# A change to a kernel

A Trainium2 kernel in Tile. Each change is traced through the code before it is run; then its result is given, and at the end why.

## The inputs

From the reference program:

~~~python
D_MODEL = 1024
BATCH = 1
SEQ = 1024
DEPTH = 2
PLE_DIM = 256
SB_HEADS = 8
SB_HEAD_DIM = 64
SB_WIDTH = SB_HEADS * SB_HEAD_DIM
RW_HEADS = 8
RW_HEAD_DIM = 64
RW_WIDTH = RW_HEADS * RW_HEAD_DIM
RW_DECAY_LORA = 64
RW_AAA_LORA = 64
RW_GATE_LORA = 160
RW_GN_EPS = 64e-5
RW_IN = 3 * RW_WIDTH + RW_DECAY_LORA + RW_AAA_LORA + RW_GATE_LORA
HYB_IN = 3 * SB_WIDTH + RW_IN
HYB_OUT = SB_WIDTH + RW_WIDTH
MLA_HEADS = 16
MLA_NOPE = 64
MLA_ROPE = 32
MLA_V = 64
MLA_Q_RANK = 384
MLA_KV_RANK = 256
MLA_DOWN = MLA_Q_RANK + MLA_KV_RANK + MLA_ROPE
ROPE_THETA = 10000.0
FFN_DIM = 2816
CONV_WIDTH = 3
Q_BLOCK = 128
NORM_EPS = 1e-6
N_EVEN = (DEPTH + 1) // 2
N_ODD = DEPTH // 2
kernel_name = "hybrid_sb_rwkv7_mla_convglu"
F32 = jnp.float32
~~~

The reference program's inputs, by name, type and shape:

~~~text
x: float32 [1, 1024, 1024]
p: float32 [2, 1, 1024, 256]
positions: int32 [1, 1024]
attn_norm: float32 [2, 1024]
ffn_norm: float32 [2, 1024]
ffn_w_in: float32 [2, 1024, 5632]
ffn_conv_w: float32 [2, 3, 2816]
ffn_conv_b: float32 [2, 2816]
ffn_w_out: float32 [2, 2816, 1024]
ple_w_proj: float32 [2, 256, 1024]
ple_norm: float32 [2, 1024]
ple_gate_norm: float32 [2, 1024]
ple_w_gate: float32 [2, 1024, 1024]
hyb_w_in: float32 [1, 1024, 3360]
hyb_w_out: float32 [1, 1024, 1024]
rw_mu: float32 [1, 1824]
rw_w0: float32 [1, 512]
rw_w2: float32 [1, 64, 512]
rw_a0: float32 [1, 512]
rw_a2: float32 [1, 64, 512]
rw_g2: float32 [1, 160, 512]
rw_k_k: float32 [1, 512]
rw_k_a: float32 [1, 512]
rw_r_k: float32 [1, 8, 64]
rw_ln_w: float32 [1, 512]
rw_ln_b: float32 [1, 512]
mla_w_down: float32 [1, 1024, 672]
mla_q_norm: float32 [1, 384]
mla_kv_norm: float32 [1, 256]
mla_w_uq: float32 [1, 384, 1536]
mla_w_ukv: float32 [1, 256, 2048]
mla_w_o: float32 [1, 1024, 1024]
final_norm: float32 [1024]
~~~

## The kernel

This version passes the check below. Parts that the changes do not touch are left out, as marked.

~~~python
from contextlib import ExitStack
import numpy as np
import concourse.bacc as bacc
import concourse.bass as bass
import concourse.tile as tile
from concourse import mybir
from concourse.bass_utils import run_bass_kernel_spmd
from concourse.masks import make_identity
F32 = mybir.dt.float32
R = mybir.dt.float32r
I32 = mybir.dt.int32
BF = mybir.dt.bfloat16
AF = mybir.ActivationFunctionType
OP = mybir.AluOpType
AX = mybir.AxisListType
PSUM = bass.MemoryType.PSUM
P = 128
S = 1024
D = 1024
KD = D // P
BW = 512
NBLK = S // BW
FFN = 2816
NFT = FFN // P
NORM_EPS = 1e-6
GN_EPS = 64e-5
HEADS = 8
PAIRS = HEADS // 2
CH = 64
NCH = S // CH
LEAD = 0.8
AHEAD = 2
WAIT = 3
SB_COST = PAIRS * KD * (KD + 1) // 2
DECAY_C = float(np.exp(-0.5))
MLA_H = 16
QR = 384
KVR = 256
ROPE_HALF = 16
MLA_SCALE = 1.0 / float(np.sqrt(96.0))
COLS = {}
def _col_layout():
    at = 0
    for name, n in (
        ("attn_norm0", 8), ("attn_norm1", 8), ("ffn_norm0", 8), ("ffn_norm1", 8),
        ("ple_norm0", 8), ("ple_norm1", 8), ("ple_gate_norm0", 8), ("ple_gate_norm1", 8),
        ("final_norm", 8),
        ("conv_b0", NFT), ("conv_b1", NFT),
        ("conv_w00", NFT), ("conv_w01", NFT), ("conv_w02", NFT),
        ("conv_w10", NFT), ("conv_w11", NFT), ("conv_w12", NFT),
        ("mu_r", 4), ("mu_k", 4), ("mu_v", 4), ("mu_l", 1), ("mu_g", 2),
        ("w0", 4), ("a0", 4), ("k_k", 4), ("k_a", 4), ("r_k", 4), ("ln_w", 8), ("ln_b", 4),
        ("q_norm", 3), ("kv_norm", 2), ("inv_freq", 1), ("rope_sign", 1),
    ):
        COLS[name] = (at, n)
        at += n
    return at
NCOLS = _col_layout()
class Trunk:
    def __init__(self, ctx, tc, t):
        self.ctx, self.tc, self.nc, self.t = ctx, tc, tc.nc, t
    def constants(self):
        nc, tc = self.nc, self.tc
        cp = self.ctx.enter_context(tc.tile_pool(name="const", bufs=1))
        self.cols = cp.tile([P, NCOLS], F32, name="cols")
        nc.sync.dma_start(out=self.cols, in_=self.t["cols"])
        self.ident = cp.tile([P, P], F32, name="ident")
        make_identity(nc, self.ident)
        self.ones = cp.tile([P, P], F32, name="ones")
        nc.vector.memset(self.ones, 1.0)
        self.eps = cp.tile([P, 2], F32, name="eps")
        nc.vector.memset(self.eps[:, 0:1], NORM_EPS)
        nc.vector.memset(self.eps[:, 1:2], GN_EPS)
        self.identb = cp.tile([P, P], BF, name="identb")
        nc.vector.tensor_copy(out=self.identb, in_=self.ident)
        self.causal, self.before = [cp.tile([P, P], BF, name=n) for n in ("causal", "before")]
        for m, sign, cmp in ((self.causal, 1, OP.is_ge), (self.before, -1, OP.is_gt)):
            nc.vector.memset(m, 0.0)
            nc.gpsimd.affine_select(out=m, in_=m, pattern=[[sign, P]], base=0, channel_multiplier=-sign, compare_op=cmp, fill=-1e30)
    def col(self, name, i=0):
        at, n = COLS[name]
        return self.cols[:, at + i:at + i + 1]
    def sumsq_step(self, pool, acc, src, first):
        nc = self.nc
        if first:
            nc.scalar.activation(out=acc, in_=src, func=AF.Square)
        else:
            sq = pool.tile([P, BW], F32, name="sq", bufs=2)
            nc.scalar.activation(out=sq, in_=src, func=AF.Square)
            nc.vector.tensor_tensor(out=acc, in0=acc, in1=sq, op=OP.add)
    def rms_from(self, pool, psum, acc, n, out):
        nc = self.nc
        ps = psum.tile([P, BW], F32, name="mm")
        nc.tensor.matmul(ps, lhsT=self.ones, rhs=acc, start=True, stop=True)
        sd = pool.tile([P, BW], F32, name="sd", bufs=1)
        nc.scalar.activation(out=sd, in_=ps, func=AF.Sqrt, scale=1.0 / n, bias=self.eps[:, 0:1])
        nc.vector.reciprocal(out=out, in_=sd)
    def split(self, hi, lo, src, eng=None):
        nc = self.nc
        nc.scalar.copy(out=hi, in_=src)
        (eng or nc.gpsimd).tensor_tensor(out=lo, in0=src, in1=hi, op=OP.subtract)
    def split_scaled(self, hi, lo, src, g):
        nc = self.nc
        nc.scalar.activation(out=hi, in_=src, func=AF.Copy, scale=g)
        nc.vector.scalar_tensor_tensor(out=lo, in0=src, scalar=g, in1=hi, op0=OP.mult, op1=OP.subtract)
    def weights(self, wp, src, kt, m, tag="", rawbufs=None, bufs=None):
        nc = self.nc
        raw = wp.tile([P, kt, m], F32, name="wraw" + tag, bufs=rawbufs or self.wbufs[0])
        nc.sync.dma_start(out=raw, in_=src)
        bufs = bufs or self.wbufs[1]
        hi = wp.tile([P, kt, m], R, name="whi" + tag, bufs=bufs)
        lo = wp.tile([P, kt, m], R, name="wlo" + tag, bufs=bufs)
        self.split(hi, lo, raw)
        return hi, lo
    def mm3(self, ps, terms, first=True, last=True):
        nc = self.nc
        seq = []
        for (wh, wl), (xh, xl) in terms:
            seq += [(wh, xh), (wh, xl), (wl, xh)]
        for i, (w, x) in enumerate(seq):
            nc.tensor.matmul(ps, lhsT=w, rhs=x, start=first and i == 0, stop=last and i == len(seq) - 1)
    def linears(self, wp, pm, xs, jobs, major=False, before=None):
        ws = []
        for src, kt, m, evac in jobs:
            kp = min(kt, 4)
            ws.append([(k, kp, self.weights(wp, src[:, k:k + kp], kp, m)) for k in range(0, kt, kp)])
        blocks = [[b] for b in range(NBLK)] if major or len(jobs) > 1 else [range(NBLK)]
        for bl in blocks:
            got = []
            for (src, kt, m, evac), pieces in zip(jobs, ws):
                ps = {b: pm.tile([P, BW], F32, name="mm") for b in bl}
                for i, (k0, kp, (wh, wl)) in enumerate(pieces):
                    for b in bl:
                        xh, xl = xs[b]
                        self.mm3(ps[b][:m], [((wh[:, k], wl[:, k]), (xh[:, k0 + k], xl[:, k0 + k])) for k in range(kp)],
                                 first=i == 0, last=i == len(pieces) - 1)
                got.append((evac, ps))
            for b in bl:
                if before:
                    before(b)
                for evac, ps in got:
                    evac(b, ps[b])
    def operand(self, pool):
        return [(pool.tile([P, KD, BW], R, name="xh", bufs=NBLK), pool.tile([P, KD, BW], R, name="xl", bufs=NBLK))
                for b in range(NBLK)]
    def norm_split(self, pool, psum, h, xs, gname, row):
        accs, rb = [], []
        for b, (xh, xl) in enumerate(xs):
# ... lines 149 to 151 left out
            acc = row.tile([P, BW], F32, name="row")
# ... lines 153 to 155 left out
        def rms(b):
            rb.append(row.tile([P, BW], F32, name="row"))
            self.rms_from(pool, psum, accs[b], D, rb[b])
        return rb, rms
    def open_tail(self, ctx):
        tc = self.tc
        self.wbufs = 3, 6
        self.xp = ctx.enter_context(tc.tile_pool(name="x", bufs=NBLK))
        self.wp = ctx.enter_context(tc.tile_pool(name="w", bufs=2))
        self.sp = ctx.enter_context(tc.tile_pool(name="s", bufs=2))
        self.row = ctx.enter_context(tc.tile_pool(name="row", bufs=6))
        self.pm = ctx.enter_context(tc.tile_pool(name="mm", bufs=8, space=PSUM))
    def block_tile(self, i, dtype=F32):
        return self.mp.tile([P, BW], dtype, name="mh" if i % 2 == 0 else "ml", bufs=8)
# ... lines 170 to 176 left out
        def job(f):
            def ev(b, ps):
                bs = slice(b * BW, (b + 1) * BW)
                nc.vector.tensor_tensor(out=h[:, f, bs], in0=h[:, f, bs], in1=ps, op=OP.add)
            return t[name][f], KD, P, ev
        self.in_groups(xs, [job(f) for f in range(KD)])
    def in_groups(self, xs, jobs, head=3, tail=3, before=None):
        n = len(jobs)
        cuts = [0, head] + list(range(head + 1, n - tail + 1)) + [n]
        for a, b in zip(cuts, cuts[1:]):
            if a < b:
                self.linears(self.wp, self.pm, xs, jobs[a:b], before=None if a else before)
    def conv_glu(self, h, layer):
# ... lines 190 to 195 left out
        def gate_up(i):
            gt = sp.tile([P, 2 + S], F32, name="gt")
# ... lines 198 to 200 left out
            def gate(b, ps):
                nc.vector.tensor_tensor(out=gt[:, 2 + b * BW:2 + (b + 1) * BW], in0=ps, in1=rb[b], op=OP.mult)
            def up(b, ps):
                o = b * BW
                u = sp.tile([P, BW], F32, name="u")
                nc.vector.tensor_tensor(out=u, in0=ps, in1=rb[b], op=OP.mult)
                c0 = sp.tile([P, BW], F32, name="c0")
# ... lines 208 to 217 left out
        for c in range(NFT // group):
# ... lines 219 to 232 left out
            for b in range(NBLK):
                bs = slice(b * BW, (b + 1) * BW)
                for f in range(KD):
                    ps = pm.tile([P, BW], F32, name="mm")
# ... lines 237 to 239 left out
    def ple(self, h, layer):
        nc, t = self.nc, self.t
        wp, sp, pm = self.wp, self.sp, self.pm
        ph = [sp.tile([P, S], R, name="ph", tag="gt") for k in range(2)]
        pl = [[sp.tile([P, BW], R, name="pl", tag=("u", "c0")[k]) for b in range(NBLK)] for k in range(2)]
        for b in range(NBLK):
            bs = slice(b * BW, (b + 1) * BW)
            for k in range(2):
                praw = wp.tile([P, BW], F32, name="praw", tag="wraw", bufs=self.wbufs[0])
# ... lines 249 to 251 left out
        eacc = [self.row.tile([P, BW], F32, name="row") for b in range(NBLK)]
        for f in range(KD):
            wh, wl = self.weights(wp, t["ple_w_proj"][layer, f], 2, P)
            for b in range(NBLK):
                bs = slice(b * BW, (b + 1) * BW)
                ps = pm.tile([P, BW], F32, name="mm")
# ... lines 258 to 263 left out
        def before(b):
            rms(b)
            eb.append(self.row.tile([P, BW], F32, name="row"))
            self.rms_from(sp, pm, eacc[b], D, eb[b])
        def job(f):
            def ev(b, ps):
                bs = slice(b * BW, (b + 1) * BW)
                g = sp.tile([P, BW], F32, name="g", tag="u")
                nc.vector.tensor_tensor(out=g, in0=ps, in1=rb[b], op=OP.mult)
                nc.scalar.activation(out=g, in_=g, func=AF.Sigmoid)
                nc.vector.scalar_tensor_tensor(out=e[f][b], in0=e[f][b], scalar=self.col(f"ple_norm{layer}", f),
                                               in1=eb[b], op0=OP.mult, op1=OP.mult)
                nc.vector.tensor_tensor(out=g, in0=g, in1=e[f][b], op=OP.mult)
                nc.vector.tensor_tensor(out=h[:, f, bs], in0=h[:, f, bs], in1=g, op=OP.add)
            return t["ple_w_gate"][layer, f], KD, P, ev
        self.in_groups(xs, [job(f) for f in range(KD)], before=before)
    def final(self, h, out):
        nc, sp = self.nc, self.sp
        for b in range(NBLK):
            bs = slice(b * BW, (b + 1) * BW)
            acc = self.row.tile([P, BW], F32, name="row")
            r = self.row.tile([P, BW], F32, name="row")
# ... lines 286 to 293 left out
    def rope_tables(self, sp, cosb, sinb, ssgn):
# ... lines 295 to 304 left out
        half_pi = sp.tile([P, 1], F32, name="half_pi", bufs=1)
        nc.vector.memset(half_pi, float(np.pi / 2))
        for b in range(NBLK):
            bs = slice(b * BW, (b + 1) * BW)
            pos = sp.tile([P, BW], I32, name="pos", tag="u")
            nc.sync.dma_start(out=pos, in_=t["positions"][0:1, bs].to_broadcast((P, BW)))
            ang = sp.tile([P, BW], F32, name="ang", tag="u")
            nc.vector.tensor_copy(out=ang, in_=pos)
            nc.vector.tensor_scalar(out=ang, in0=ang, scalar1=self.col("inv_freq"), scalar2=None, op0=OP.mult)
            k = sp.tile([P, BW], F32, name="turns", tag="c0")
# ... lines 315 to 324 left out
    def mla_front(self, ctx, h, close_h):
        nc, tc, t = self.nc, self.tc, self.t
        wp, sp, pm, row = self.wp, self.sp, self.pm, self.row
        cosb, sinb = [sp.tile([P, S], F32, name=n, tag="gt") for n in ("cosb", "sinb")]
# ... lines 329 to 333 left out
        cp = ctx.enter_context(tc.tile_pool(name="mla_c", bufs=1, side="right"))
        qn = [cp.tile([P, 3, S], R, name=f"qn{i}") for i in range(2)]
        kvn = [cp.tile([P, 2, S], R, name=f"kvn{i}") for i in range(2)]
        krope = cp.tile([P, S], R, name="krope")
        def down(c, accs, f, src):
            def ev(b, ps):
                nc.vector.tensor_tensor(out=c[f][b], in0=ps, in1=rb[b], op=OP.mult)
                self.sumsq_step(sp, accs[b], c[f][b], f == 0)
            return t["mla_w_down"][src], KD, P, ev
        lat = []
        for nt in (3, 2):
            lat.append(([[self.block_tile(b) for b in range(NBLK)] for f in range(nt)],
                        [row.tile([P, BW], F32, name="row") for b in range(NBLK)]))
        def rotated(b, ps):
            bs = slice(b * BW, (b + 1) * BW)
            kr = self.block_tile(b)
            nc.vector.tensor_tensor(out=kr[64:], in0=ps[64:], in1=rb[b][64:], op=OP.mult)
            t1 = sp.tile([P, BW], F32, name="t1", tag="u")
            t2 = sp.tile([P, BW], F32, name="t2", tag="c0")
            nc.vector.tensor_tensor(out=t1[64:96], in0=kr[64:96], in1=cosb[64:96, bs], op=OP.mult)
            nc.vector.tensor_tensor(out=t2[64:96], in0=kr[96:128], in1=ssgn[b][96:128], op=OP.mult)
            nc.vector.tensor_tensor(out=t1[64:96], in0=t1[64:96], in1=t2[64:96], op=OP.add)
            self.split(krope[64:96, bs], krope[96:128, bs], t1[64:96], eng=nc.vector)
# ... lines 357 to 359 left out
        for (c, accs), dst, gname in zip(lat, (qn, kvn), ("q_norm", "kv_norm")):
            nt = len(c)
            for b in range(NBLK):
                bs = slice(b * BW, (b + 1) * BW)
                r = row.tile([P, BW], F32, name="row")
# ... lines 365 to 370 left out
    def mla_rope(self, qn, cosb, sinb):
# ... lines 372 to 374 left out
        for g in range(2):
            ws = [self.weights(wp, t["mla_w_uq"][8 + 2 * g + j], 3, P) for j in range(2)]
            for b in range(NBLK):
                bs = slice(b * BW, (b + 1) * BW)
                pr = []
                for wh, wl in ws:
                    ps = pm.tile([P, BW], F32, name="mm")
                    self.mm3(ps, [((wh[:, k], wl[:, k]), (qn[0][:, k, bs], qn[1][:, k, bs])) for k in range(3)])
                    pr.append(ps)
                a = [sp.tile([P, BW], F32, name=f"ra{j}", tag=("u", "c0")[j % 2]) for j in range(4)]
# ... lines 385 to 397 left out
    def mla_attention(self, qn, kvn, krope, qrope):
        nc, tc, t = self.nc, self.tc, self.t
        with ExitStack() as ctx:
            cp = ctx.enter_context(tc.tile_pool(name="at_c", bufs=1))
            wp = ctx.enter_context(tc.tile_pool(name="at_w", bufs=2))
            sp = ctx.enter_context(tc.tile_pool(name="at_s", bufs=2))
            qp = ctx.enter_context(tc.tile_pool(name="at_q", bufs=4))
            vp = ctx.enter_context(tc.tile_pool(name="at_v", bufs=2))
            pm = ctx.enter_context(tc.tile_pool(name="at_p", bufs=3, space=PSUM))
            ps_ = ctx.enter_context(tc.tile_pool(name="at_ps", bufs=3, space=PSUM))
            po = ctx.enter_context(tc.tile_pool(name="at_po", bufs=2, space=PSUM))
            mask = cp.tile([P, BW], F32, name="mask")
# ... lines 410 to 412 left out
            kh = [cp.tile([P, S], R, name=f"kh{i}") for i in range(4)]
            kl = [cp.tile([P, S], R, name=f"kl{i}") for i in range(4)]
# ... lines 415 to 419 left out
            def prep(p):
                if p % 2 == 0:
                    v = vp.tile([P, KD, 4 * 64], F32, name="v")
                    wh, wl = self.weights(wp, t["mla_w_uv"][p // 2], 2, 256, tag="v", rawbufs=1, bufs=1)
                    for tt in range(KD):
                        ts = slice(tt * P, (tt + 1) * P)
                        ps = pm.tile([P, BW], F32, name="mm")
# ... lines 427 to 429 left out
                qh = [qp.tile([P, S], R, name="qh") for e in range(2)]
                ql = [qp.tile([P, S], R, name="ql") for e in range(2)]
# ... lines 432 to 435 left out
                for (w, kt, src, dh, dl) in ((t["mla_w_uk"][p], 2, kvn, [kh[i] for i in ki], [kl[i] for i in ki]),
                                             (t["mla_w_uq"][p], 3, qn, qh, ql)):
                    wh, wl = self.weights(wp, w, kt, P, tag="q", rawbufs=2, bufs=2)
                    for b in range(NBLK):
                        bs = slice(b * BW, (b + 1) * BW)
                        ps = pm.tile([P, BW], F32, name="mm")
# ... lines 442 to 446 left out
                for e in range(2):
                    mx = sp.tile([P, 8, 2], F32, name="mx")
                    nm = sp.tile([P, 8], F32, name="nm")
                    for i in range(8):
                        for c in range(i // 4 + 1):
                            n = BW if c < i // 4 else (i % 4 + 1) * P
                            ps = pm.tile([P, BW], F32, name="mm")
# ... lines 454 to 457 left out
                            else:
                                junk = sp.tile([P, BW], mybir.dt.bfloat16, name="junk", bufs=1)
# ... lines 460 to 463 left out
                    pt = pm.tile([P, BW], F32, name="mm")
                    nc.tensor.transpose(out=pt[:8, :P], in_=nm, identity=self.ident)
                    nmr = sp.tile([P, P], R, name="nmr")
# ... lines 467 to 469 left out
            def attend(p):
                qh, ql, ki = q[p]
                v = vg[p // 2]
                for b in range(NBLK):
                    nj = 4 * (b + 1)
                    op_ = po.tile([P, BW], F32, name="o")
                    acc = [sp.tile([P, BW], F32, name=f"acc{e}") for e in range(2)]
                    w0 = [None, None]
                    for j in range(nj):
# ... lines 479 to 483 left out
                        for e in range(2):
                            s = ps_.tile([P, BW], F32, name="s")
# ... lines 486 to 490 left out
                            w = sp.tile([P, BW], F32, name="w", bufs=6)
# ... lines 492 to 506 left out
                    den = pm.tile([P, BW], F32, name="mm")
                    for e in range(2):
                        nc.tensor.matmul(den[64 * e:64 * e + 64], lhsT=self.ones[:, :64], rhs=acc[e], start=True, stop=True)
                    rec = sp.tile([P, BW], F32, name="rec")
# ... lines 511 to 519 left out
    def hybrid_constants(self, ctx):
        nc, tc, t = self.nc, self.tc, self.t
        cp = ctx.enter_context(tc.tile_pool(name="hconst", bufs=1))
        self.hc = c = {}
        c["omu"] = cp.tile([P, 19], F32, name="omu")
# ... lines 525 to 528 left out
        c["block"] = cp.tile([P, P], F32, name="block")
# ... lines 530 to 532 left out
        for name, cmp in (("after", OP.is_gt), ("from", OP.is_ge)):
            c[name] = m = cp.tile([P, CH], F32, name=name)
# ... lines 535 to 538 left out
        c["rk"] = cp.tile([P, PAIRS, P], F32, name="rk")
        for p in range(PAIRS):
            nc.vector.tensor_scalar(out=c["rk"][:, p], in0=c["block"], scalar1=self.col("r_k", p), scalar2=None, op0=OP.mult)
        c["egc"] = cp.tile([P, NCH, PAIRS], F32, name="egc")
# ... lines 543 to 547 left out
    def hybrid(self, h, close_h, open_blocks):
        with ExitStack() as ctx:
            self.hybrid_constants(ctx)
            self.hybrid_in(h, close_h)
            open_blocks()
            o = [[self.block_tile(b) for b in range(NBLK)] for k in range(KD)]
            self.hybrid_mix(o)
        return o
    def hybrid_in(self, h, close_h):
        nc, tc, t, hc, hd = self.nc, self.tc, self.t, self.hc, self.hd
        with ExitStack() as ctx:
            xp = ctx.enter_context(tc.tile_pool(name="hy_x", bufs=1))
            wp = ctx.enter_context(tc.tile_pool(name="hy_w", bufs=2))
            sp = ctx.enter_context(tc.tile_pool(name="hy_s", bufs=1))
            pm = ctx.enter_context(tc.tile_pool(name="hy_p", bufs=4, space=PSUM))
            pk = ctx.enter_context(tc.tile_pool(name="hy_pk", bufs=1, space=PSUM))
            pa = ctx.enter_context(tc.tile_pool(name="hy_pa", bufs=2, space=PSUM))
            row = ctx.enter_context(tc.tile_pool(name="hy_row", bufs=4))
            self.wbufs = 2, 3
            xs = self.operand(xp)
            lora = xp.tile([P, S], F32, name="lora")
            rb, rms = self.norm_split(sp, pm, h, xs, "attn_norm0", row)
            close_h()
            hc["keep"] = xp.tile([P, BW // CH, CH], F32, name="keep")
            nc.vector.memset(hc["keep"], 1.0)
            nc.vector.memset(hc["keep"][:, :, 0:1], 0.0)
            hc["wa"] = xp.tile([P, 512], F32, name="wa")
            nc.sync.dma_start(out=hc["wa"], in_=t["rw_wa"])
            tp = ctx.enter_context(tc.tile_pool(name="hy_t", bufs=1, side="right"))
            def mixed(src, m, mu, omu, done, first=False):
                pf = sp.tile([P, 1 + S], F32, name="pf", bufs=1)
                nc.vector.memset(pf[:m, 0:1], 0.0)
                def ev(b, ps):
                    o = b * BW
                    nc.vector.tensor_tensor(out=pf[:m, 1 + o:1 + o + BW], in0=ps[:m], in1=rb[b][:m], op=OP.mult)
                    part = sp.tile([P, BW], F32, name="part", tag="sq", bufs=2)
                    nc.scalar.activation(out=part[:m], in_=pf[:m, 1 + o:1 + o + BW], func=AF.Copy, scale=omu[:m])
                    out = done(b)
                    nc.vector.scalar_tensor_tensor(out=out[:m], in0=pf[:m, o:o + BW], scalar=mu[:m], in1=part[:m],
                                                   op0=OP.mult, op1=OP.add)
                self.linears(wp, pm, xs, [(src, KD, m, ev)], first, before=rms if first else None)
            mixed(t["hyb_w_in"][0], P, self.col("mu_l"), hc["omu"][:, 12:13], lambda b: lora[:, b * BW:(b + 1) * BW], first=True)
            nc.scalar.activation(out=lora[0:64], in_=lora[0:64], func=AF.Tanh)
            def rwkv(p):
                tiles = {}
                for j, (name, off) in enumerate((("r", 0), ("k", 4), ("v", 8))):
                    got = []
                    def done(b):
                        got.append(tp.tile([P, BW], F32, name="x" + name, bufs=2 if name == "v" else 4))
                        return got[-1]
                    mixed(t["hyb_w_in"][1 + 3 * p + j], P, self.col("mu_" + name, p), hc["omu"][:, off + p:off + p + 1], done)
                    tiles[name] = got
                for b in range(NBLK):
                    self.rwkv_prepare(tp, pk, pa, lora, p, b, tiles["v"][b], tiles["r"][b], tiles["k"][b])
            def gate_in():
                got = [[], []]
                for j, m in enumerate((P, 32)):
                    w = t["hyb_w_in"][1 + 3 * PAIRS] if m == P else t["hyb_w_gl"]
                    def done(b):
                        got[j].append(tp.tile([P, BW], F32, name="xg", tag="xr", bufs=4))
                        return got[j][-1]
                    mixed(w, m, self.col("mu_g", j), hc["omu"][:, 13 + j:14 + j], done)
                raw, gh, gl, raw1 = [tp.tile([P, 512], F32 if n[0] == "r" else R, name="g2" + n, tag="xk", bufs=4)
# ... lines 611 to 615 left out
                gs = tp.tile([P, 512], R, name="g2s", tag="xv", bufs=2)
                nc.scalar.copy(out=gs[:96], in_=raw1[:96])
                nc.vector.tensor_tensor(out=gs[32:64], in0=raw1[32:64], in1=gs[32:64], op=OP.subtract)
                for b in range(NBLK):
# ... lines 620 to 622 left out
                    xh, xl = [tp.tile([P, BW], R, name="sg" + n, tag="sg", bufs=2) for n in "hl"]
                    xs1 = tp.tile([P, BW], R, name="sgs", tag="a", bufs=2)
# ... lines 625 to 628 left out
                    for p in range(PAIRS):
                        cols = slice(p * P, (p + 1) * P)
                        ps = pa.tile([P, BW], F32, name="aux")
                        self.mm3(ps, [((gh[:, cols], gl[:, cols]), (xh, xl))], last=False)
                        nc.tensor.matmul(ps, lhsT=gs[:96, cols], rhs=xs1[:96], start=False, stop=True)
                        out = tp.tile([P, BW], F32, name="gate", tag="em", bufs=2)
                        nc.scalar.copy(out=out, in_=ps)
                        nc.sync.dma_start(out=hd["gate"][p, :, b * BW:(b + 1) * BW], in_=out)
            def stick(p):
                for j, name in enumerate(("sq", "sk", "sv")):
                    def ev(b, ps):
                        bs = slice(b * BW, (b + 1) * BW)
                        st = tp.tile([P, BW], F32, name="st", bufs=2)
                        nc.vector.scalar_tensor_tensor(out=st, in0=ps, scalar=0.125 if name == "sq" else 1.0, in1=rb[b],
                                                       op0=OP.mult, op1=OP.mult)
                        if name == "sv":
                            tr = pa.tile([P, BW], F32, name="aux")
                            for i in range(4):
                                nc.tensor.transpose(out=tr[:, i * P:(i + 1) * P], in_=st[:, i * P:(i + 1) * P], identity=self.ident)
                            st = tp.tile([P, BW], F32, name="stv", tag="vs", bufs=2)
                            nc.scalar.copy(out=st, in_=tr)
                            nc.sync.dma_start(out=hd[name][p, :, bs], in_=st)
                        else:
                            hl = [tp.tile([P, BW], R, name="st" + x) for x in "hl"]
# ... lines 653 to 669 left out
    def rwkv_prepare(self, tp, pk, pa, lora, p, b, v, r, k):
        nc, hc, hd = self.nc, self.hc, self.hd
        bs = slice(b * BW, (b + 1) * BW)
        n = BW // CH
        ch = lambda x: x.rearrange("p (c t) -> p c t", t=CH)
        cols = slice(p * P, (p + 1) * P)
        def temp(name, shape=None, bufs=1):
            return tp.tile(shape or [P, BW], F32, name=name, bufs=bufs)
        tr = pa.tile([P, BW], F32, name="aux")
# ... lines 679 to 688 left out
        for i, (dst, bias) in enumerate(((sg, "w0"), (a, "a0"))):
            rows = slice(64 * i, 64 * i + 64)
            ps = pa.tile([P, BW], F32, name="aux")
# ... lines 692 to 698 left out
        nc.vector.memset(ep[:, :, 0:1], 1.0)
        nc.scalar.activation(out=ep[:, :, 1:], in_=ch(gs), func=AF.Exp, scale=-DECAY_C)
        nc.scalar.activation(out=em, in_=gs, func=AF.Exp, scale=DECAY_C)
        nc.vector.tensor_copy(out=hc["egc"][:, b * n:(b + 1) * n, p], in_=ep[:, :, CH])
# ... lines 703 to 706 left out
        ps = pa.tile([P, BW], F32, name="aux")
        nc.tensor.matmul(ps, lhsT=hc["block"], rhs=sq, start=True, stop=True)
        nc.vector.tensor_scalar(out=sq, in0=ps, scalar1=1e-24, scalar2=None, op0=OP.max)
        nc.vector.reciprocal(out=sq, in_=sq)
        nc.vector.scalar_tensor_tensor(out=sq, in0=k, scalar=kk, in1=sq, op0=OP.mult, op1=OP.mult)
        nc.vector.tensor_tensor(out=ch(ar[:, 0]), in0=ch(sq), in1=ep[:, :, 0:CH], op=OP.mult)
        nc.vector.tensor_tensor(out=ch(ar[:, 1]), in0=ch(r), in1=ep[:, :, 1:], op=OP.mult)
        nc.vector.scalar_tensor_tensor(out=sg, in0=k, scalar=kk, in1=a, op0=OP.mult, op1=OP.mult)
        for e, rows in enumerate((slice(0, 64), slice(64, 128))):
            nc.gpsimd.tensor_tensor(out=bk[rows, :, 2 * e], in0=ch(sg)[rows], in1=ch(em)[rows], op=OP.mult)
        kn = temp("kn")
        nc.scalar.activation(out=kn, in_=a, func=AF.Identity, scale=self.col("k_a", p), bias=hc["omu"][:, 15 + p:16 + p])
        nc.vector.tensor_tensor(out=kn, in0=kn, in1=k, op=OP.mult)
        nc.gpsimd.tensor_tensor(out=bk[:, :, 1], in0=ch(kn), in1=ch(em), op=OP.mult)
        nc.vector.tensor_tensor(out=kn, in0=kn, in1=r, op=OP.mult)
        ps = pa.tile([P, BW], F32, name="aux")
        nc.tensor.matmul(ps, lhsT=hc["rk"][:, p], rhs=kn, start=True, stop=True)
        bv = tp.tile([P, BW], F32, name="bv", tag="sq")
# ... lines 725 to 732 left out
        for e in range(2):
            rows = slice(64 * e, 64 * e + 64)
            ps = pa.tile([P, BW], F32, name="aux")
            for c in range(n):
                nc.tensor.transpose(out=ps[:, c * CH:(c + 1) * CH], in_=bk[rows, c, e:e + 2].rearrange("p a t -> p (a t)"),
                                    identity=self.ident[rows, rows])
            (nc.vector.tensor_copy if e else nc.scalar.copy)(out=bks[:, e], in_=ch(ps))
            nc.sync.dma_start(out=hd["bk"][p, e, :, bs], in_=bks[:, e].rearrange("p c t -> p (c t)"))
        for c0 in range(0, n, 4):
# ... lines 742 to 745 left out
            for e in range(2):
                rows, other = slice(64 * e, 64 * e + 64), slice(64 - 64 * e, 128 - 64 * e)
                ps = pk.tile([P, 4, P], F32, name=f"pk{e}")
# ... lines 749 to 759 left out
    def rwkv_invert(self, tp, g):
        nc, hd = self.nc, self.hd
        H = CH // 2
        la = tp.tile([P, H, H], F32, name="la")
        x = tp.tile([P, H, H], F32, name="xinv")
# ... lines 765 to 773 left out
        for s in range(H - 1):
            m, w = H - 1 - s, s + 1
            tmp = tp.tile([P, H * H // 4], F32, name="itmp", bufs=2)
            prod = tmp[:, :m * w].rearrange("p (a b) -> p a b", b=w)
            nc.vector.tensor_tensor(out=prod, in0=la[:, s, s + 1:].unsqueeze(2).to_broadcast((P, m, w)),
                                    in1=x[:, s:s + 1, 0:w].to_broadcast((P, m, w)), op=OP.mult)
            nc.vector.tensor_tensor(out=x[:, s + 1:, 0:w], in0=x[:, s + 1:, 0:w], in1=prod, op=OP.subtract)
        xt = tp.tile([P, H, H], F32, name="xinvt", tag="la")
        nc.vector.tensor_copy(out=xt, in_=x.rearrange("p a b -> p b a"))
        xd = self.tc.dram_tile([2, P, H * H], F32, name=f"xinv{g}")
        for i, src in enumerate((x, xt)):
            nc.sync.dma_start(out=xd[i], in_=src.rearrange("p a b -> p (a b)"))
        return xd
    def rwkv_merge(self, tp, pa, g, xd):
        nc, hd = self.nc, self.hd
        H = CH // 2
        for p in range(2):
            full = tp.tile([P, NCH, CH], F32, name="xfull")
            a21 = tp.tile([P, NCH, H], F32, name="a21")
            x1 = tp.tile([P, NCH, H], F32, name="x1")
            px = tp.tile([P, NCH, H], F32, name="px")
            for e in range(2):
                row = 64 * e
                nc.gpsimd.memset(full[row + H:row + 2 * H, :, 0:H], 0.0)
                nc.sync.dma_start(out=a21[row:row + H], in_=hd["at"][2 * g + p, row:row + H].rearrange("s (c t) -> s c t", t=CH)[:, :, H:])
                for b in range(2):
                    lane = ((p * 2 + e) * 2 + b) * NCH
                    part = xd[:, lane:lane + NCH].rearrange("i c (s t) -> i s c t", t=H)
                    nc.sync.dma_start(out=full[row + H * b:row + H * b + H, :, H * b:H * b + H], in_=part[1])
                    if b == 0:
                        nc.sync.dma_start(out=x1[row:row + H], in_=part[0])
            for e in range(2):
                top, bot = slice(64 * e, 64 * e + H), slice(64 * e + H, 64 * e + 2 * H)
                ps = pa.tile([P, NCH, H], F32, name="aux")
                for c in range(NCH):
                    nc.tensor.matmul(ps[bot, c], lhsT=a21[top, c], rhs=x1[top, c], start=True, stop=True)
                nc.scalar.copy(out=px[bot], in_=ps[bot])
                ps = pa.tile([P, NCH, H], F32, name="aux")
                for c in range(NCH):
                    nc.tensor.matmul(ps[top, c], lhsT=px[bot, c], rhs=full[bot, c, H:], start=True, stop=True)
                nc.scalar.activation(out=full[top, :, H:], in_=ps[top], func=AF.Copy, scale=-1.0)
            nc.sync.dma_start(out=hd["xt"][2 * g + p], in_=full.rearrange("p c t -> p (c t)"))
    def hybrid_mix(self, o):
        tc = self.tc
        with ExitStack() as ctx:
            rp = ctx.enter_context(tc.tile_pool(name="rw_p", bufs=1))
            pc = ctx.enter_context(tc.tile_pool(name="rw_ps", bufs=1, space=PSUM))
            pz = ctx.enter_context(tc.tile_pool(name="mix_z", bufs=2, space=PSUM))
            pw = ctx.enter_context(tc.tile_pool(name="mix_w", bufs=2, space=PSUM))
            y = rp.tile([P, NCH, PAIRS, 64], F32, name="y")
            chain = self.rwkv_chain(ctx, pc, y)
            first, second = self.stick_breaking(ctx, pz, pw, o)
            finish = self.rwkv_out(ctx, pw, y, o)
            units = [(p, i, e) for p in range(PAIRS) for i in range(KD) for e in range(2)]
            total = sum(i + 1 for _, i, _ in units)
            done, steps, due = 0, 0, []
            for n, unit in enumerate(units):
                if n == 0:
                    for u in units[:AHEAD]:
                        first(*u)
                if n + AHEAD < len(units):
                    first(*units[n + AHEAD])
                done += unit[1] + 1
                while steps < 3 * NCH and steps * total * LEAD < done * 3 * NCH:
                    next(chain)
                    steps += 1
                    if steps % (3 * NCH // NBLK) == 0:
                        next(finish)
                        due.append(n + WAIT)
                second(*unit)
                if due and n >= due[0]:
                    next(finish)
                    due.pop(0)
            for _ in finish:
                pass
    def rwkv_chain(self, ctx, pp, y):
        nc, tc, hc, hd = self.nc, self.tc, self.hc, self.hd
        W = 2
        wp = ctx.enter_context(tc.tile_pool(name="rc_w", bufs=2))
        sp = ctx.enter_context(tc.tile_pool(name="rc_s", bufs=2))
        zp = ctx.enter_context(tc.tile_pool(name="rc_z", bufs=1))
        rho = [zp.tile([P, 2, PAIRS, W, CH], F32, name=f"rho{i}") for i in range(2)]
        xbd = [zp.tile([P, PAIRS, W, P], F32, name=f"xbd{i}") for i in range(2)]
        for z in rho + xbd:
            nc.gpsimd.memset(z, 0.0)
        halves = even, odd = slice(0, 64), slice(64, 128)
        def stacks(c):
            st = sp.tile([P, 2, 2, PAIRS, 64], F32, name="stacks", bufs=3)
            for e, rows in enumerate((odd, even)):
                src = hd["vr"][:, rows, c * CH:(c + 1) * CH].rearrange("q p i -> p q i")
                for j in range(2):
                    nc.sync.dma_start(out=st[rows, j, e], in_=src)
            return st[:, 0], st[:, 1]
        def window(c):
            ts = slice(c * CH, (c + W) * CH)
            i = (c // W) % 2
            rv, qq, bk = [wp.tile([P, 2, PAIRS, W, CH], F32, name=n) for n in ("rv", "qq", "bk")]
            for dst, n in ((rv, "rv"), (bk, "bk"), (qq, "qq")):
                for e in range(2):
                    nc.sync.dma_start(out=dst[:, e], in_=hd[n][:, e, :, ts].rearrange("q p (c t) -> p q c t", t=CH))
            for e, rows in enumerate(halves):
                nc.sync.dma_start(out=rho[i][rows, e], in_=hd["rho"][:, rows, ts].rearrange("q p (c t) -> p q c t", t=CH))
                for d in range(W):
                    nc.sync.dma_start(out=xbd[i][rows, :, d, rows],
                                      in_=hd["xt"][:, rows, (c + d) * CH:(c + d + 1) * CH].rearrange("q p t -> p q t"))
            return rv, qq, bk, rho[i], xbd[i]
        sv, uv = stacks(0)
        ahead = window(0)
        nc.vector.memset(sv[even, 0], 0.0)
        nc.vector.memset(sv[odd, 1], 0.0)
        for c in range(NCH):
            w = c % W
            if w == 0:
                rv, qq, bk, rh, xb = ahead
                if c + W < NCH:
                    ahead = window(c + W)
            ps = pp.tile([P, PAIRS, 64], F32, name="ch", bufs=2)
            for p in range(PAIRS):
                for e in range(2):
                    nc.tensor.matmul(ps[halves[e], p], lhsT=rv[:, e, p, w], rhs=sv[:, e, p], start=True, stop=True)
            rs = sp.tile([P, PAIRS, 64], F32, name="rs")
            nc.scalar.activation(out=rs, in_=ps, func=AF.Copy, scale=-1.0)
            yield
            ps = pp.tile([P, PAIRS, 64], F32, name="ch", bufs=2)
            for p in range(PAIRS):
                nc.tensor.matmul(ps[:, p], lhsT=xb[:, p, w], rhs=rs[:, p], start=True, stop=True)
            nc.scalar.copy(out=uv[even, 0], in_=ps[even])
            nc.scalar.copy(out=uv[odd, 1], in_=ps[odd])
            yield
            if c + 1 < NCH:
                nsv, nuv = stacks(c + 1)
                ps = pp.tile([P, PAIRS, 64], F32, name="ch", bufs=2)
                for p in range(PAIRS):
                    for e in range(2):
                        nc.tensor.matmul(ps[halves[e], p], lhsT=bk[:, e, p, w], rhs=uv[:, e, p], start=True, stop=True)
                for e, rows in enumerate(halves):
                    nc.vector.tensor_tensor(out=nsv[rows, e], in0=ps[rows], in1=sv[rows, e], op=OP.add)
                    nc.vector.tensor_tensor(out=nsv[rows, e], in0=nsv[rows, e],
                                            in1=hc["egc"][rows, c].unsqueeze(2).to_broadcast((64, PAIRS, 64)), op=OP.mult)
            py = pp.tile([P, PAIRS, 64], F32, name="py", bufs=1)
            for p in range(PAIRS):
                for e in range(2):
                    out = py[halves[1 - e], p]
                    nc.tensor.matmul(out, lhsT=rh[:, e, p, w], rhs=sv[:, e, p], start=True, stop=False)
                    nc.tensor.matmul(out, lhsT=qq[:, e, p, w], rhs=uv[:, e, p], start=False, stop=True)
            nc.scalar.copy(out=y[:, c], in_=py)
            if c + 1 < NCH:
                sv, uv = nsv, nuv
            yield
    def rwkv_out(self, ctx, pw, y, o):
        nc, tc, t, hc, hd = self.nc, self.tc, self.t, self.hc, self.hd
        sp = ctx.enter_context(tc.tile_pool(name="ro_s", bufs=1))
        G, n = 4, BW // CH
        bc = lambda x: x.unsqueeze(3).to_broadcast((P, G, PAIRS, 64))
        for b in range(NBLK):
            bs = slice(b * BW, (b + 1) * BW)
            groups = [slice(c, c + G) for c in range(b * n, (b + 1) * n, G)]
            def load(p):
                got = []
                for name in ("bv", "gate"):
                    got.append(sp.tile([P, BW], F32, name=name, bufs=2))
                    nc.sync.dma_start(out=got[-1], in_=hd[name][p, :, bs])
                return got
            ahead = [load(p) for p in range(2)]
            stat = sp.tile([P, 2, NCH, PAIRS], F32, name="stat")
            mean, var = stat[:, 0], stat[:, 1]
            for cs in groups:
                nc.vector.tensor_reduce(out=mean[:, cs], in_=y[:, cs], axis=AX.X, op=OP.add)
                nc.vector.tensor_scalar(out=mean[:, cs], in0=mean[:, cs], scalar1=1.0 / 64, scalar2=None, op0=OP.mult)
                nc.vector.tensor_tensor(out=y[:, cs], in0=y[:, cs], in1=bc(mean[:, cs]), op=OP.subtract)
                for c in range(cs.start, cs.stop, 2):
                    sq = sp.tile([P, 2, PAIRS, 64], F32, name="gsq")
                    nc.scalar.activation(out=sq, in_=y[:, c:c + 2], func=AF.Square)
                    nc.vector.tensor_reduce(out=var[:, c:c + 2], in_=sq, axis=AX.X, op=OP.add)
            vs = var[:, b * n:(b + 1) * n]
            nc.scalar.activation(out=vs, in_=vs, func=AF.Sqrt, scale=1.0 / 64, bias=self.eps[:, 1:2])
            nc.vector.reciprocal(out=vs, in_=vs)
            for cs in groups:
                nc.vector.tensor_tensor(out=y[:, cs], in0=y[:, cs], in1=bc(var[:, cs]), op=OP.mult)
            yield
            for p in range(PAIRS):
                bv, gate = ahead[p]
                out = o[PAIRS + p][b]
                for cs in groups:
                    at = slice((cs.start - b * n) * CH, (cs.stop - b * n) * CH)
                    ps = pw.tile([P, G, P], F32, name="tr")
                    for i in range(G):
                        nc.tensor.transpose(out=ps[0:64, i], in_=y[:, cs.start + i, p], identity=self.ident)
                    for e, rows in enumerate((slice(0, 64), slice(64, 128))):
                        view = lambda x: x[rows, at].rearrange("p (c t) -> p c t", t=CH)
                        nc.vector.scalar_tensor_tensor(out=view(out), in0=ps[0:64, :, 64 - 64 * e:128 - 64 * e],
                                                       scalar=self.col("ln_w", 2 * p + e)[0:64], in1=view(bv),
                                                       op0=OP.mult, op1=OP.add)
                nc.gpsimd.tensor_tensor(out=out, in0=out, in1=gate, op=OP.mult)
                if p + 2 < PAIRS:
                    ahead.append(load(p + 2))
            yield
    def stick_breaking(self, ctx, pz, pw, o):
        nc, tc, hd = self.nc, self.tc, self.hd
        sp = ctx.enter_context(tc.tile_pool(name="sb_s", bufs=2))
        po = ctx.enter_context(tc.tile_pool(name="sb_o", bufs=1, space=PSUM))
        zero = sp.tile([P, 1], F32, name="zero", bufs=1)
        nc.gpsimd.memset(zero, 0.0)
        def load(p):
            v = sp.tile([P, KD, P], F32, name="v")
            nc.sync.dma_start(out=v, in_=hd["sv"][p].rearrange("s (c x) -> s c x", x=P))
            sets = []
            for e in range(2):
                rows = slice(64 * e, 64 * e + 64)
                q, kh, kl = [sp.tile([P, S], R, name=n, bufs=3) for n in ("q", "kh", "kl")]
                for i, half in enumerate((slice(0, 64), slice(64, 128))):
                    nc.sync.dma_start(out=q[half].bitcast(F32), in_=hd["sq"][p, i, rows])
                    nc.sync.dma_start(out=kh[half].bitcast(F32), in_=hd["sk"][p, 0, rows])
                    nc.sync.dma_start(out=kl[half].bitcast(F32), in_=hd["sk"][p, 1, rows])
                sets.append((q, kh, kl))
            return v, sets
        pairs = [load(0)]
        weights, outs = {}, {}
        def first(p, i, e):
            if (i, e) == (2, 0) and p + 1 < PAIRS:
                pairs.append(load(p + 1))
            q, kh, kl = pairs[p][1][e]
            ts = slice(i * P, (i + 1) * P)
            n = (i + 1) * P
            stay = sp.tile([P, S + 1], F32, name="stay", bufs=4)
            take = sp.tile([P, S], F32, name="take", bufs=4)
            nc.vector.memset(stay[:, n:n + 1], 1.0)
            for c in range(0, n, BW):
                m = min(BW, n - c)
                z = pz.tile([P, BW], F32, name="z")
                nc.tensor.matmul(z[:, :m], lhsT=q[:, ts], rhs=kh[:, c:c + m], start=True, stop=False)
                if c + m == n:
                    nc.tensor.matmul(z[:, m - P:m], lhsT=self.identb, rhs=self.before, start=False, stop=False)
                nc.tensor.matmul(z[:, :m], lhsT=q[:, ts], rhs=kl[:, c:c + m], start=False, stop=True)
                nc.scalar.activation(out=stay[:, c:c + m], in_=z[:, :m], func=AF.Sigmoid, scale=-1.0)
                nc.scalar.activation(out=take[:, c:c + m], in_=z[:, :m], func=AF.Sigmoid)
            nc.vector.tensor_tensor_scan(out=stay[:, 0:n][:, ::-1], data0=stay[:, 0:n][:, ::-1], data1=zero.to_broadcast((P, n)),
                                         initial=1.0, op0=OP.mult, op1=OP.add)
            nc.vector.tensor_tensor(out=take[:, :n], in0=take[:, :n], in1=stay[:, 1:n + 1], op=OP.mult)
            weights[p, i, e] = take
        def second(p, i, e):
            take = weights.pop((p, i, e))
            w = sp.tile([P, KD, P], F32, name=f"wt{e}", bufs=1)
            for c in range(0, i + 1, 4):
                m = min(4, i + 1 - c)
                tr = pw.tile([P, 4, P], F32, name="tr")
                for j in range(m):
                    nc.tensor.transpose(out=tr[:, j], in_=take[:, (c + j) * P:(c + j + 1) * P], identity=self.ident)
                nc.scalar.copy(out=w[:, c:c + m], in_=tr[:, :m])
            outs[e] = w
            if e:
                v = pairs[p][0]
                out = po.tile([P, P], F32, name="o")
                for j in range(i + 1):
                    for h in range(2):
                        nc.tensor.matmul(out[64 * h:64 * h + 64], lhsT=v[:, j, 64 * h:64 * h + 64], rhs=outs[h][:, j],
                                         start=j == 0, stop=j == i)
                nc.vector.tensor_copy(out=o[p][i // 4][:, i % 4 * P:i % 4 * P + P], in_=out)
        return first, second
    def pool_tile(self, ctx, name, side):
        pool = ctx.enter_context(self.tc.tile_pool(name=name, bufs=1, side=side))
        return pool.tile([P, KD, S], F32, name=name)
    def open_blocks(self):
        self.mp = self.ctx.enter_context(self.tc.tile_pool(name="blocks", bufs=8, side="right"))
    def run(self):
        nc, t = self.nc, self.t
        self.constants()
        def load(src):
            def into(h):
                for b in range(NBLK):
                    bs = slice(b * BW, (b + 1) * BW)
                    for k in range(KD):
                        nc.sync.dma_start(out=h[:, k, bs], in_=src[:, k, bs])
            return into
        with ExitStack() as c_x:
            x = self.pool_tile(c_x, "x", "right")
            load(t["x"])(x)
            o = self.hybrid(x, c_x.close, self.open_blocks)
        with ExitStack() as c_mla:
            with ExitStack() as c_h, ExitStack() as c_tail:
                h = self.pool_tile(c_h, "h", "right")
                self.open_tail(c_tail)
                self.out_proj("hyb_w_out", o, load(t["x"]), h)
                self.conv_glu(h, 0)
                self.ple(h, 0)
                hd = self.tc.dram_tile([P, KD, S], F32, name="hd")
                for b in range(NBLK):
                    bs = slice(b * BW, (b + 1) * BW)
                    for k in range(KD):
                        nc.sync.dma_start(out=hd[:, k, bs], in_=h[:, k, bs])
                front = self.mla_front(c_mla, h, c_h.close)
            o = self.mla_attention(*front)
        h = self.pool_tile(self.ctx, "h1", "right")
        self.open_tail(self.ctx)
        self.out_proj("mla_w_o", o, load(hd), h)
        self.conv_glu(h, 1)
        self.ple(h, 1)
        self.final(h, t["out"])
INPUTS = ("x", "p", "positions", "cols", "ffn_w_in", "ffn_w_out", "ple_w_proj", "ple_w_gate", "hyb_w_in", "hyb_w_gl", "hyb_w_out",
          "rw_wa", "rw_g2", "mla_w_down", "mla_w_uq", "mla_w_uk", "mla_w_uv", "mla_w_o")
def _blocks(w, cols=P):
    k, m = w.shape
    return np.ascontiguousarray(w.reshape(k // P, P, m // cols, cols).transpose(2, 1, 0, 3))
def _feat(v):
    return v.reshape(-1, P).T
def layout(inputs):
    g = {k: np.asarray(v) for k, v in inputs.items()}
    a = {}
    a["x"] = np.ascontiguousarray(g["x"][0].T.reshape(KD, P, S).transpose(1, 0, 2))
    a["p"] = np.ascontiguousarray(g["p"][:, 0].transpose(0, 2, 1).reshape(2, 2, P, S).transpose(0, 2, 1, 3))
    a["ffn_w_in"] = np.stack([_blocks(w) for w in g["ffn_w_in"]])
    a["ffn_w_out"] = g["ffn_w_out"]
    a["ple_w_proj"] = np.stack([_blocks(w) for w in g["ple_w_proj"]])
    a["ple_w_gate"] = np.stack([_blocks(w) for w in g["ple_w_gate"]])
    cols = np.zeros((P, NCOLS), np.float32)
    def put(name, v):
        at, n = COLS[name]
        cols[:, at:at + n] = _feat(v)
# ... lines 1092 to 1126 left out
    put("inv_freq", np.tile(inv, P // ROPE_HALF))
    put("rope_sign", np.tile(np.repeat(np.float32([-1.0, 1.0]), ROPE_HALF), P // 32))
# ... lines 1129 to 1142 left out
def kernel(**inputs):
    arrays = layout(inputs)
    nc = bacc.Bacc("TRN2", target_bir_lowering=False, num_devices=1)
    t = {n: nc.dram_tensor(f"in_{n}", arrays[n].shape, mybir.dt.from_np(arrays[n].dtype), kind="ExternalInput").ap() for n in INPUTS}
    t["out"] = nc.dram_tensor("out_0", (P, KD, S), F32, kind="ExternalOutput").ap()
    with tile.TileContext(nc) as tc, ExitStack() as ctx:
        Trunk(ctx, tc, t).run()
    r = run_bass_kernel_spmd(nc, [{f"in_{n}": arrays[n] for n in INPUTS}], core_ids=[0])
    out = r.results[0]["out_0"]
    return np.ascontiguousarray(out.transpose(1, 0, 2).reshape(D, S).T)[None]
~~~

## The check

Each version is built for the chip and then run in the instruction-level simulator with its race detector on. The run must end, and the outputs must be finite and agree with the reference within bounds. A version can fail by a data race, a semaphore race, a deadlock, NaN or inf, wrong values, a read of memory that it has not written, or a refusal by the build. The simulator fills memory that was never written with NaN and refuses most reads of bytes that still belong to an earlier tile. Tile gives a tile its slot at its first write; tiles of one tag take their slots in the order in which the code first writes them, while other ready work may be reordered; a deadlock over slots is found when the kernel is built.

## Change 1, to the kernel above

~~~diff
--- before.py
+++ after.py
@@ -28,9 +28,9 @@
 PAIRS = HEADS // 2
 CH = 64
 NCH = S // CH
-LEAD = 0.8
+LEAD = 0.85
 AHEAD = 2
-WAIT = 3
+WAIT = 4
 SB_COST = PAIRS * KD * (KD + 1) // 2
 DECAY_C = float(np.exp(-0.5))
 MLA_H = 16
@@ -887,14 +887,14 @@
                 rv, qq, bk, rh, xb = ahead
                 if c + W < NCH:
                     ahead = window(c + W)
-            ps = pp.tile([P, PAIRS, 64], F32, name="ch", bufs=2)
+            ps = pp.tile([P, PAIRS, 64], F32, name="ch", bufs=1)
             for p in range(PAIRS):
                 for e in range(2):
                     nc.tensor.matmul(ps[halves[e], p], lhsT=rv[:, e, p, w], rhs=sv[:, e, p], start=True, stop=True)
             rs = sp.tile([P, PAIRS, 64], F32, name="rs")
             nc.scalar.activation(out=rs, in_=ps, func=AF.Copy, scale=-1.0)
             yield
-            ps = pp.tile([P, PAIRS, 64], F32, name="ch", bufs=2)
+            ps = pp.tile([P, PAIRS, 64], F32, name="ch", bufs=1)
             for p in range(PAIRS):
                 nc.tensor.matmul(ps[:, p], lhsT=xb[:, p, w], rhs=rs[:, p], start=True, stop=True)
             nc.scalar.copy(out=uv[even, 0], in_=ps[even])
@@ -902,7 +902,7 @@
             yield
             if c + 1 < NCH:
                 nsv, nuv = stacks(c + 1)
-                ps = pp.tile([P, PAIRS, 64], F32, name="ch", bufs=2)
+                ps = pp.tile([P, PAIRS, 64], F32, name="ch", bufs=1)
                 for p in range(PAIRS):
                     for e in range(2):
                         nc.tensor.matmul(ps[halves[e], p], lhsT=bk[:, e, p, w], rhs=uv[:, e, p], start=True, stop=True)
@@ -971,7 +971,7 @@
     def stick_breaking(self, ctx, pz, pw, o):
         nc, tc, hd = self.nc, self.tc, self.hd
         sp = ctx.enter_context(tc.tile_pool(name="sb_s", bufs=2))
-        po = ctx.enter_context(tc.tile_pool(name="sb_o", bufs=1, space=PSUM))
+        po = ctx.enter_context(tc.tile_pool(name="sb_o", bufs=2, space=PSUM))
         zero = sp.tile([P, 1], F32, name="zero", bufs=1)
         nc.gpsimd.memset(zero, 0.0)
         def load(p):
~~~

### Trace

1. The diff, in order.
- `LEAD` 0.8 to 0.85: the pacing test `steps * total * LEAD < done * 3 * NCH` in `hybrid_mix`.
- `WAIT` 3 to 4: the offset in `due.append(n + WAIT)`.
- Three `ch` tiles in `rwkv_chain`, PSUM pool `rw_ps`: `bufs` 2 to 1.
- `sb_o` PSUM pool of `stick_breaking`: `bufs` 1 to 2, tag `o`.

2. PSUM space. Each tile is padded to one bank, and the Trainium skill's PSUM page gives 8 banks of 2 KiB per partition. `ch` is [P, 4, 64] F32 = 1024 B, one bank. Before: ch 2 + py 1 + mix_z `z` 2 + mix_w `tr` 2 + sb_o 1 = 8. After: 1 + 1 + 2 + 2 + 2 = 8. The pools of `hybrid_in` are closed by its own ExitStack, and `open_tail` comes later, so the total still fits.

3. Does one `ch` slot deadlock? Per chunk there are three tiles. The first is written by 8 matmuls and read by `nc.scalar.activation(out=rs, in_=ps, ...)`. The second is written by 4 matmuls reading `rs` and `xb`, then read by two scalar copies into `uv`. Its first write needs the first tile's release, which depends only on the `rs` activation, already a data predecessor. The third is written with `rhs=uv[:, e, p]`, whose producers are the second tile's readers. Its own readers are the `nsv` additions, and the next chunk's first tile takes `rhs=sv`, which is that `nsv`. Each release therefore depends only on work that comes before the next writer. The chain is serial already.

4. Does anything between need the tensor queue out of turn? The third tile's readers also need `stacks(c + 1)`, bufs=3: slot of chunk c-2, whose last readers are the `py` matmuls of c-2, emitted earlier. `py` bufs=1 waits on `nc.scalar.copy(out=y[:, c], in_=py)`, emitted before. No later instruction is waited on. That closes the cycle question for the chain.

5. Two `o` slots: `out = po.tile(...)` is allocated in `second` when e is 1, written by matmuls, read by `tensor_copy` at once. A second slot only relaxes the wait. Both halves h write different quadrants, 64h to 64h+64, of one bank; `start=j == 0` clears only bank × quadrants written, so the interleaved groups of h=0 and h=1 keep separate bits, independent of the slot count.

6. Pacing. total = 4 × 2 × 36 = 288; 3·NCH = 48. The test is steps·244.8 < done·48, or steps < done·0.196. At the last unit done = 288: 48·0.85 = 40.8 < 48, so all 48 steps still run. Step k (from 0) is allowed once done > 5.1k; step 48 is taken at done > 239.7.
First trips: n=0, done 1: step 1 taken (0 < 48). n=1, done 2: 244.8 < 96 fails. n=4, done 6 after units of i=0,0,1,1,2 gives done 9: 244.8 < 432, step 2, 489.6 < 432 fails.

7. The finish protocol: `next(finish)` when steps is 24 and 48. The generator yields twice per block. Step 24 is taken when done > 117.3, in p=1: 72 per pair, 45.3 in, after i=5 both (42) and i=6 first (49), so done 121, n = 16+12 = 28. The statistics run over chunks 0 to 7; 24 steps complete chunks 0 to 7 exactly, since the third `next` of a chunk emits the `y[:, c]` copy before its yield. `due` = 32.

8. Step 48: done > 239.7, p=3 begins at 216; 23.7 in: i=5 first gives 15·2=30 after i=0–4, and i=4 first gives 25, so done 241, n = 48+8 = 56. Due 60 ≤ 63. At n=32 the first due fires (the output part of block 0), well before n=56. The order stays stats, out, stats, out.

9. Could `next(finish)` raise StopIteration? Four yields and four calls: 28, 32, 56, 60. The fourth returns at the final yield; `for _ in finish` exhausts it. `next(chain)` is called 48 times for 48 yields.

10. Output ordering across `o`: `rwkv_out` writes `o[PAIRS + p][b]`, `second` writes `o[p]`; disjoint. `pw` tag `tr` is shared by `second` and `rwkv_out`, each tile read straight after its writes, so moving the call by one unit only shifts the order of allocations. `first(n+2)` needs `take` bufs=4 with at most three live, unchanged by WAIT. `bv` and `gate` bufs=2: loads of p+2 follow p's uses in order; block 1's loads come at step 48, after block 0's output at n=32.

11. Weighing. Riskiest is the single `ch` slot, closed because no reader of a tile, such as `nc.scalar.activation(out=rs, in_=ps, ...)` or the copies into `uv`, needs the next tile's write. Banks stay at 8, and the finish calls keep their order. The forecast is a pass.

Verdict before the run: it passes the check (chance of passing: 95 in 100).

### Result

The version passed the check.

## Why change 1 passed

A near version read memory that it had not written, or went out of bounds:

~~~text
RuntimeError: Attempt to read data for sbuf tensor y_4030 (id: 601) accessed memory that's potentially conflicting with
  - xh_161 (line 144, 
~~~

From that version to this one:

~~~diff
--- before.py
+++ after.py
@@ -29,7 +29,7 @@
 CH = 64
 NCH = S // CH
-LEAD = 1.1
+LEAD = 0.85
 AHEAD = 2
-WAIT = 8
+WAIT = 4
 SB_COST = PAIRS * KD * (KD + 1) // 2
 DECAY_C = float(np.exp(-0.5))
@@ -888,5 +888,5 @@
                 if c + W < NCH:
                     ahead = window(c + W)
-            ps = pp.tile([P, PAIRS, 64], F32, name="ch", bufs=2)
+            ps = pp.tile([P, PAIRS, 64], F32, name="ch", bufs=1)
             for p in range(PAIRS):
                 for e in range(2):
@@ -895,5 +895,5 @@
             nc.scalar.activation(out=rs, in_=ps, func=AF.Copy, scale=-1.0)
             yield
-            ps = pp.tile([P, PAIRS, 64], F32, name="ch", bufs=2)
+            ps = pp.tile([P, PAIRS, 64], F32, name="ch", bufs=1)
             for p in range(PAIRS):
                 nc.tensor.matmul(ps[:, p], lhsT=xb[:, p, w], rhs=rs[:, p], start=True, stop=True)
@@ -903,5 +903,5 @@
             if c + 1 < NCH:
                 nsv, nuv = stacks(c + 1)
-                ps = pp.tile([P, PAIRS, 64], F32, name="ch", bufs=2)
+                ps = pp.tile([P, PAIRS, 64], F32, name="ch", bufs=1)
                 for p in range(PAIRS):
                     for e in range(2):
@@ -972,5 +972,5 @@
         nc, tc, hd = self.nc, self.tc, self.hd
         sp = ctx.enter_context(tc.tile_pool(name="sb_s", bufs=2))
-        po = ctx.enter_context(tc.tile_pool(name="sb_o", bufs=1, space=PSUM))
+        po = ctx.enter_context(tc.tile_pool(name="sb_o", bufs=2, space=PSUM))
         zero = sp.tile([P, 1], F32, name="zero", bufs=1)
         nc.gpsimd.memset(zero, 0.0)
~~~

The easiest place to break is the pacing loop in `hybrid_mix`. Nothing after it drains the chain: `for _ in finish: pass` exhausts only `finish`. The chain's 48 `next(chain)` steps must therefore all pass `steps * total * LEAD < done * 3 * NCH` while `done` runs to 288.

With `LEAD = 0.85`, the last step (steps = 47) needs done above 47 × 5.1 = 239.7. That is met at n=56, so every `nc.scalar.copy(out=y[:, c], in_=py)` is issued before the statistics of block 1.

With 1.1, a step is taken only while `steps` is below 48/1.1 = 43.6, so only 44 steps run. Steps 43 and 44 are the first two of chunk 14, so `y[:, 14]` and `y[:, 15]` are never written. Steps never reach 48, and `for _ in finish` then runs block 1's statistics, which read them. The message fits: reading `y` hits bytes conflicting with the earlier `xh`. Chunks 14 and 15 are the likely ones, as the excerpt names no slice.

The rule comes from code arithmetic plus the checker's refusal of unwritten or stale bytes. The single `ch` slot is safe because `rs`, `uv` and `nsv` already serialize its three tiles. The PSUM total stays at 8 banks.

On a chip. No chip run of this version is shown, and a pass in the simulator leaves that open.

The trace in hindsight. The forecast was right. Step 6 decided it, with "48·0.85 = 40.8 < 48, so all 48 steps still run"; steps 7 to 9 placed the finish calls at n = 28, 32, 56, 60, which recount correctly.
Step 6 is false in a detail: "n=4, done 6 after units of i=0,0,1,1,2 gives done 9 ... step 2". Step 2 is already taken at n=3, where done is 6 and 244.8 < 288; at n=4 no step is taken, as 489.6 < 432 fails.
Step 8 is false in "i=5 first gives 15·2=30": 30 is the sum after both i=4 units; i=5 first gives 36. Its done 241 and n=56 are right.
Step 10 is false in "moving the call by one unit": `LEAD` moves the steps too, so the two output calls go from n = 30 and 56 to n = 32 and 60, by two and four units. Its conclusion, that only the order of allocations shifts, stands.
Step 11 ranked the `ch` slot riskiest, above the pacing. The pass settles the slot and bank doubts for the checker only.

To carry over. When a pacing constant meters a generator that no later loop drains, compute how many steps the last unit allows and compare that with the number its consumer needs.
